# A change to a kernel

A Trainium2 kernel in raw Bass for eight cores. Each change is traced through the code before it is run; then its result is given, and at the end why.

## The inputs

From the reference program:

~~~python
D_MODEL = 1024
BATCH = 8
SEQ = 2048
DEPTH = 1
DEC_BATCH = 128
DEC_SEQ = 1
PAST_LEN = 16384
PAGE_SIZE = 128
D_MIX = D_MODEL
D_A = D_MIX // 2
D_B = D_MIX - D_A
N_HEADS_A = 8
HEAD_DIM_A = D_A // N_HEADS_A
N_GROUPS_B = 8
CHUNK = 128
CONV_W = 3
D_FF = 4 * D_MODEL
N_MOD = 6
D_IN = 2 * D_A + 3 * D_B
EPS = 1e-6
kernel_name = 'hymba_gmlp_shortconv_step'
def setup_inputs(seed: int = 0) -> dict:
    key = jax.random.key(seed)
    ks = jax.random.split(key, 20)
    nrm = lambda k, s: jax.random.normal(k, s, jnp.float32)
    return {
        'x_prompt': nrm(ks[0], (BATCH, SEQ, D_MODEL)),
        'x_sample': nrm(ks[1], (DEC_BATCH, DEC_SEQ, D_MODEL)),
        'c_prompt': nrm(ks[2], (BATCH, D_MODEL)),
        'c_sample': nrm(ks[3], (DEC_BATCH, D_MODEL)),
        'state_conv': nrm(ks[4], (DEPTH, DEC_BATCH, CONV_W - 1, D_B)),
        'g_mix': 1.0 + 0.02 * nrm(ks[5], (DEPTH, D_MODEL)),
        'w_ada': nrm(ks[6], (DEPTH, D_MODEL, N_MOD * D_MODEL)) * D_MODEL ** -0.5,
        'b_ada': 0.02 * nrm(ks[7], (DEPTH, N_MOD * D_MODEL)),
        'w_in': nrm(ks[8], (DEPTH, D_MODEL, D_IN)) * D_MODEL ** -0.5,
        'g_v': 1.0 + 0.02 * nrm(ks[9], (DEPTH, D_A)),
        'w_s': nrm(ks[10], (DEPTH, N_HEADS_A, CHUNK, CHUNK)) * CHUNK ** -0.5,
        'b_s': 1.0 + 0.02 * nrm(ks[11], (DEPTH, N_HEADS_A, CHUNK)),
        'w_conv': nrm(ks[12], (DEPTH, CONV_W, D_B)) * CONV_W ** -0.5,
        'w_out': nrm(ks[13], (DEPTH, D_MIX, D_MODEL)) * D_MIX ** -0.5,
        'g_ffn': 1.0 + 0.02 * nrm(ks[14], (DEPTH, D_MODEL)),
        'w_ff1': nrm(ks[15], (DEPTH, D_MODEL, D_FF)) * D_MODEL ** -0.5,
        'w_ff2': nrm(ks[16], (DEPTH, D_FF, D_MODEL)) * D_FF ** -0.5,
        'g_final': 1.0 + 0.02 * nrm(ks[17], (D_MODEL,)),
    }
~~~

## The kernel

This version passes the check below. Parts that the changes do not touch are left out, as marked.

~~~python
import contextlib
import numpy as np
import concourse.bass as bass
import concourse.mybir as mybir
from concourse.bass_utils import run_bass_kernel_spmd
F32 = mybir.dt.float32
BF16 = mybir.dt.bfloat16
U8 = mybir.dt.uint8
AF = mybir.ActivationFunctionType
ALU = mybir.AluOpType
AX = mybir.AxisListType
NCORES = 8
D = 1024
SEQ = 2048
NS_TOK = 16
DA = 512
DFF = 4096
DIN = 2560
EPS = 1e-6
TILE = 256
ESZ = {F32: 4, BF16: 2, U8: 1}
_DBG = [None]
class Buf:
    __slots__ = ("name", "w", "r")
    def __init__(self, name):
        self.name = name
        self.w = None
        self.r = []
class Sched:
    ENG = ("pe", "act", "dve", "pool", "sp")
    def __init__(self):
        self.ops = {e: [] for e in self.ENG}
        self.cnt = {e: 0 for e in self.ENG}
        self.waited = {e: {} for e in self.ENG}
        self.dma_tot = {}
        self.out_sems = set()
# ... lines 37 to 64 left out
    def _record(self, h, reads, writes):
        for b in writes:
            b.w = h
            b.r = []
        for b in reads:
            b.r.append(h)
    def op(self, e, fn, reads=(), writes=()):
        waits = self._waits(e, reads, writes)
        self.cnt[e] += 1
        h = ("E", e, self.cnt[e])
        self.ops[e].append((waits, fn, ("c_" + e, 1)))
        self._record(h, reads, writes)
        return h
    def dma(self, q, out, in_, reads, writes, sem, is_output=False, noncontig=False, after=()):
        waits = self._waits(q, list(reads) + list(after), writes)
        s = "d_" + sem
        self.dma_tot[s] = self.dma_tot.get(s, 0) + 16
        h = ("D", s, self.dma_tot[s])
        if noncontig:
            fn = lambda eng, o=out, i=in_: eng.dma_start(out=o, in_=i, allow_slow_non_contiguous=True)
        else:
            fn = lambda eng, o=out, i=in_: eng.dma_start(out=o, in_=i)
        self.ops[q].append((waits, fn, (s, 16)))
        self._record(h, reads, writes)
        if is_output:
            self.out_sems.add(s)
        return h
def alias_after(new_bufs, old_bufs):
    hs = []
    for b in old_bufs:
        if b.w is not None:
            hs.append(b.w)
        hs.extend(b.r)
    for nb in new_bufs:
        nb.w = None
        nb.r = list(hs)
def landed(b):
    n = Buf(b.name)
    n.w = b.w
    return n
def bufs(*names):
    return [Buf(n) for n in names]
def build_nc():
    nc = bass.Bass("TRN2", target_bir_lowering=False)
    S = Sched()
    def din(name, shape):
        return nc.dram_tensor(name, shape, F32, kind="ExternalInput").ap()
    def dout(name, shape):
        return nc.dram_tensor(name, shape, F32, kind="ExternalOutput").ap()
# ... lines 114 to 123 left out
    x1_scr = nc.dram_tensor("x1_scr", [SEQ, D], F32).ap()
    mod_scr = nc.dram_tensor("mod_scr", [6, D], F32).ap()
    TOTAL = 212700
    arena = nc.alloc_sbuf_tensor("arena", [128, TOTAL], U8).ap()
    cur = [0]
    def view(off, n, dt):
        return arena[:, off:off + n * ESZ[dt]].bitcast(dt)
    def take(name, n, dt):
        off = (cur[0] + 31) // 32 * 32
        cur[0] = off + n * ESZ[dt]
        assert cur[0] <= TOTAL, (name, cur[0])
        return view(off, n, dt), Buf(name), off
    ff2_off = cur[0]
    win_g = {nm: take("win_" + nm, 8 * 512, BF16) for nm in "uvBCh"}
    w_in_g = {nm: t[0].rearrange("p (k n) -> p k n", k=8) for nm, t in win_g.items()}
    win_b = {nm: t[1] for nm, t in win_g.items()}
    w_out_t, _, _ = take("w_out", 8 * D, BF16)
    w_out_v = w_out_t.rearrange("p (k n) -> p k n", k=8)
    wout_b = bufs("wout0", "wout1")
    zt4, _, _ = take("z", 4 * (TILE + 2), F32)
# ... lines 144 to 150 left out
    ff1_v = [t.rearrange("p (k n) -> p k n", k=8) for t, _, _ in f1w]
    ff1_b = [b for _, b, _ in f1w]
# ... lines 153 to 161 left out
    hT2 = take("hT2", 8 * TILE, BF16)
# ... lines 163 to 167 left out
    bsrow, bsrow_b, _ = take("bsrow", 512, F32)
    bsrow3 = bsrow.rearrange("p (r t) -> p r t", r=4)
    bstmp, bstmp_b, _ = take("bstmp", 512, F32)
    bslo, bslo_b, _ = take("bslo", 512, BF16)
    xS, xS_b, _ = take("xS", 128, F32)
    scS, scS_b, _ = take("scS", 128, F32)
    ind2, ind2_b, _ = take("ind2", 128, F32)
    sc2, sc2_b, _ = take("sc2", 8, F32)
# ... lines 176 to 180 left out
    sqv, sqv_b, _ = take("sqv", DA, F32)
# ... lines 182 to 186 left out
    f1zone_b = [vgs[0][1], vgs[1][1], sqv_b, vn[0][1], vn[1][1], uT[0][1], uT[1][1],
                Csb[0][1], Csb[1][1], accb[0][1], accb[1][1]]
    bT = [take("bT%d" % i, 4 * TILE, BF16) for i in range(3)] + [bT3]
    tmpx = [take("tmpx%d" % i, 512, F32) for i in range(2)]
    X = [take("X%d" % i, D, F32) for i in range(4)] + X45
    tmpA, tmpA_b, tmpA_off = take("tmpA", D, F32)
    cend = cur[0]
    cur[0] = tmpA_off
    wmT, wmT_b, _ = take("wmT", 8 * 128, BF16)
    wmT3 = wmT.rearrange("p (h t) -> p h t", h=8)
    gvB, gvB_b, _ = take("gvB", DA, F32)
    assert cur[0] <= cend
    cur[0] = cend
    bsK, bsK_b, _ = take("bsK", 4 * 128, BF16)
    indK, indK_b, _ = take("indK", 128, BF16)
    vbK, vbK_b, _ = take("vbK", 512, BF16)
    onesK, onesK_b, _ = take("onesK", 128, BF16)
    scw, scw_b, _ = take("scw", 8, F32)
    siluCT, siluCT_b, _ = take("siluCT", 8 * 17, BF16)
    siluCT3 = siluCT.rearrange("p (k t) -> p k t", k=8)
    xbc, xbc_b, _ = take("xbc", 128, F32)
    rowst, rowst_b, _ = take("rowst", 128, F32)
    blk, blk_b, _ = take("blk", 2, F32)
    shT, shT_b, _ = take("shT", 8 * 34, BF16)
    shT3 = shT.rearrange("p (k t) -> p k t", k=8)
    bA, _, _ = take("bA", 16, F32)
    bA_b = {nm: Buf("bA_" + nm) for nm in "uChB"}
    bF, _, _ = take("bF", 32, F32)
    bF_b = bufs("bF0", "bF1")
    hbs = [take("hb%d" % i, D, BF16) for i in range(2)]
    hT = [take("hT%d" % i, 8 * TILE, BF16) for i in range(2)] + [hT2]
    g1B, g1B_b, _ = take("g1B", D, F32)
    gt1B, gt1B_b, _ = take("gt1B", D, F32)
    identb, identb_b, _ = take("identb", 128, BF16)
    identf, identf_b, _ = take("identf", 128, F32)
    ones, ones_b, _ = take("ones", 128, F32)
    cst, cst_b, _ = take("cst", 88, F32)
    mhalf, mhalf_b, _ = take("mhalf", 16, F32)
    modT = []
    for i in range(6):
        t, b, _ = take("modT%d" % i, 8 * 17, F32)
        modT.append((t.rearrange("p (k t) -> p k t", k=8), b))
    stat, _, _ = take("stat", 104, F32)
    stat_b = bufs(*["stat%d" % i for i in range(104)])
    x1sT, x1sT_b, _ = take("x1sT", 128, F32)
    hsT, hsT_b, _ = take("hsT", 8 * 18, BF16)
    hsT3 = hsT.rearrange("p (k t) -> p k t", k=8)
    mixsT, mixsT_b, _ = take("mixsT", 128, BF16)
    mixsT3 = mixsT.rearrange("p (k t) -> p k t", k=8)
    f1Ts, f1Ts_b, f1Ts_off = take("f1Ts", 512, BF16)
    f1Ts3 = f1Ts.rearrange("p (f t) -> p f t", f=32)
    xsT, xsT_b = view(f1Ts_off, 128, F32), Buf("xsT")
    zhist, zhist_b = view(f1Ts_off + 512, 128, F32), Buf("zhist")
    rsS, rsS_b, _ = take("rsS", 16, F32)
    sw = [take("sw%d" % i, 64, F32) for i in range(5)]
    swA, swA_b = view(sw[0][2], 128, F32), [sw[0][1], sw[1][1]]
    swB, swB_b = view(sw[2][2], 128, F32), [sw[2][1], sw[3][1]]
    C_BADA, C_GMIX, C_GFFN, C_GFIN, C_GV, C_CONV = 0, 48, 56, 64, 72, 76
    banks = []
    for b in range(8):
        banks.append((nc.alloc_psum_tensor("ps%d" % b, [128, 512], F32).ap(), Buf("bank%d" % b)))
    bank_i = [0]
    def next_bank():
        b = banks[bank_i[0] % 7]
        bank_i[0] += 1
        return b
    statc = {"row": 0, "v": 0, "s": 0}
    def new_stat(n=1):
        kind, lo, size = {1: ("row", 0, 24), 8: ("v", 24, 48), 16: ("s", 72, 32)}[n]
        c = statc[kind]
        if c + n > size:
            c = 0
        statc[kind] = c + n
        c += lo
        return stat[:, c:c + n], stat_b[c:c + n]
    WIN_COLS = {"u": 0, "v": 512, "B": 1024, "C": 1536, "h": 2048}
    BA_COL = {"u": 0, "C": 4, "h": 8, "B": 12}
# ... lines 264 to 267 left out
    wff2_src = w_ff2.rearrange("(k p) n -> p k n", p=128)
    def mm_group(out, pairs):
        def fn(e):
            ins = None
            n = len(pairs)
            for i, (l, r) in enumerate(pairs):
                ins = e.matmul(out, lhsT=l, rhs=r, start=(i == 0), stop=(i == n - 1))
            return ins
        return fn
    def act(out, in_, func, reads, writes, **kw):
        S.op("act", lambda e: e.activation(out=out, in_=in_, func=func, **kw), reads=reads, writes=writes)
    def tt(eng, out, in0, in1, op, reads, writes):
        S.op(eng, lambda e: e.tensor_tensor(out=out, in0=in0, in1=in1, op=op), reads=reads, writes=writes)
    def stt(out, in0, scalar, in1, op0, op1, reads, writes):
        S.op("dve", lambda e: e.scalar_tensor_tensor(out=out, in0=in0, scalar=scalar, in1=in1, op0=op0, op1=op1),
             reads=reads, writes=writes)
    def load(dst, src, writes, sem, reads=(), after=()):
        S.dma("sp", dst, src, list(reads), writes, sem, after=after)
    ADA_SLOT = {2: 0, 3: 1, 0: 2, 1: 3, 4: 0, 5: 1, 6: 2, 7: 3, 8: 0, 9: 1, 10: 2, 11: 3}
    def ada_dma(q):
        s = ADA_SLOT[q]
        S.dma("pool", ff1_v[s], wada_src[:, :, q * 512:(q + 1) * 512], [], [ff1_b[s]], ff1_b[s].name)
    def ada_cols(q):
        s = ADA_SLOT[q]
        i, hf = q // 2, q % 2
        bk, bkb = next_bank()
        def fn(e):
            ins = None
            for cc in range(4):
                for k in range(8):
                    ins = e.matmul(bk[:, cc * 17:(cc + 1) * 17], lhsT=ff1_v[s][:, k, cc * 128:(cc + 1) * 128],
                                   rhs=siluCT3[:, k, :], start=(k == 0), stop=(k == 7))
            return ins
# ... lines 301 to 304 left out
        if i in (1, 4):
            gcol = C_GMIX if i == 1 else C_GFFN
            stt(m[:, hf * 4:hf * 4 + 4, :], m[:, hf * 4:hf * 4 + 4, :], 1.0,
                cst[:, gcol + hf * 4:gcol + hf * 4 + 4].unsqueeze(2).broadcast_to([128, 4, 17]),
                ALU.add, ALU.mult, [mb, cst_b], [mb])
    def ada_bcast(q, dst, dst_b, col, col_b):
        i, hf = q // 2, q % 2
        m, mb = modT[i]
# ... lines 313 to 315 left out
        bk, bkb = next_bank()
        def fn(e):
            ins = None
            for c in range(4):
                ins = e.matmul(bk[:, c * 128:(c + 1) * 128], lhsT=col4[:, c, :], rhs=identf, start=True, stop=True)
            return ins
# ... lines 322 to 324 left out
    def ada_row(i):
        m, mb = modT[i]
        bk, bkb = next_bank()
        S.op("pe", lambda e: e.transpose(bk[0:8, 0:128], m[:, :, 16], identf), reads=[mb, identf_b], writes=[bkb])
        st, sb = rowst[0:8, :], [rowst_b]
        S.op("dve", lambda e: e.tensor_copy(out=st, in_=bk[0:8, 0:128]), reads=[bkb], writes=sb)
        S.dma("sp", mod_scr[i:i + 1, :].rearrange("o (c n) -> (o c) n", c=8), st, sb, [modrow_b[i]], "modrow%d" % i)
    def bcast_load(i, dst, dst_b):
        load(dst, mod_scr[i:i + 1, :].partition_broadcast(128), [dst_b], dst_b.name, reads=[modrow_b[i]])
    def row_rs(src, src_b, junk, junk_b):
        ss, ss_b = new_stat()
        ms, ms_b = new_stat()
        rs, rs_b = new_stat()
        act(junk, src, AF.Square, [src_b], junk_b + ss_b, accum_out=ss)
        S.op("dve", lambda e: e.tensor_scalar(out=ms, in0=ss, scalar1=1.0 / D, scalar2=EPS, op0=ALU.mult, op1=ALU.add),
             reads=ss_b, writes=ms_b)
        tt("pool", rs, ms, mhalf[:, 0:1], ALU.pow, ms_b + [mhalf_b], rs_b)
        return rs, rs_b
    def n_load(tl, j, after=()):
        xt, xb, _ = X[tl["x"] + j]
        if tl["kind"] == "A":
            load(xt, x_p[tl["row0"] + j * 128: tl["row0"] + (j + 1) * 128, :], [xb], xb.name, after=after)
        else:
            load(xt, x1_scr[tl["row0"] + j * 128: tl["row0"] + (j + 1) * 128, :], [xb], xb.name, reads=[tl["x1b"][j]])
    def n_stats(tl, j):
        xt, xb, _ = X[tl["x"] + j]
        hb, hbb, _ = hbs[j]
        tl.setdefault("rs", {})[j] = row_rs(xt, xb, hb, [hbb])
    def n_mod(tl, j):
        xt, xb, _ = X[tl["x"] + j]
        rs, rs_b = tl["rs"][j]
        hb, hbb, _ = hbs[j]
        stt(hb, xt, rs, g1B, ALU.mult, ALU.mult, [xb, g1B_b] + rs_b, [hbb])
    def sh_split(i, dst3, dst_b, c0):
        m, mb = modT[i]
        S.op("dve", lambda e: e.tensor_copy(out=dst3[:, :, c0], in_=m[:, :, 16]), reads=[mb], writes=dst_b)
        tt("dve", dst3[:, :, c0 + 1], m[:, :, 16], dst3[:, :, c0], ALU.subtract, [mb] + dst_b, dst_b)
    def n_tr(tl, j, k0=0, k1=8):
        hb, hbb, _ = hbs[j]
        ht, htb, _ = hT[tl["h"]]
        bk, bkb = next_bank()
        psb = bk.bitcast(BF16)
        n = k1 - k0
        def fn(e):
            ins = None
            for k in range(k0, k1):
                ins = e.transpose(psb[:, (k - k0) * 128:(k - k0 + 1) * 128], hb[:, k * 128:(k + 1) * 128], identb)
            return ins
        S.op("pe", fn, reads=[hbb, identb_b], writes=[bkb])
        act(ht.rearrange("p (k t) -> p k t", k=8)[:, k0:k1, j * 128:(j + 1) * 128],
            psb[:, 0:n * 128].rearrange("p (k t) -> p k t", k=n), AF.Copy, [bkb], [htb])
    def h3_of(tl):
        ht, htb, _ = hT[tl["h"]]
        return ht.rearrange("p (k t) -> p k t", k=8), htb
    def win_job(tl, nm, c):
        h3, htb = h3_of(tl)
        lo = c * 128
        bk, bkb = next_bank()
        S.op("pe", mm_group(bk[:, 0:TILE], [(w_in_g[nm][:, k, lo:lo + 128], h3[:, k, :]) for k in range(8)]),
             reads=[htb, win_b[nm]], writes=[bkb])
        return bk, bkb
    def win_bias(nm):
        bk, bkb = next_bank()
        def fn(e):
            ins = None
            for c in range(4):
                for k in range(8):
                    ins = e.matmul(bk[:, c * 2:c * 2 + 2], lhsT=w_in_g[nm][:, k, c * 128:(c + 1) * 128], rhs=shT3[:, k, 0:2],
                                   start=(k == 0), stop=(k == 7))
            return ins
        S.op("pe", fn, reads=[shT_b, win_b[nm]], writes=[bkb])
        o = BA_COL[nm]
        S.op("dve", lambda e: e.tensor_reduce(out=bA[:, o:o + 4], in_=bk[:, 0:8].rearrange("p (c t) -> p c t", c=4), axis=AX.X, op=ALU.add),
             reads=[bkb], writes=[bA_b[nm]])
    def v_bias():
        bk, bkb = next_bank()
        S.op("pe", mm_group(bk[0:34, :], [(shT3[:, k, :], w_in_g["v"][:, k, :]) for k in range(8)]), reads=[shT_b, win_b["v"]], writes=[bkb])
        S.op("dve", lambda e: e.tensor_copy(out=vbK[0:34, :], in_=bk[0:34, :]), reads=[bkb], writes=[vbK_b])
        tt("dve", vbK[32:34, :], bk[32:34, :], vbK[32:34, :], ALU.subtract, [bkb, vbK_b], [vbK_b])
    def bcol(nm, c):
        return bA[:, BA_COL[nm] + c:BA_COL[nm] + c + 1]
    def A_u(tl, c):
        ut, ub, _ = uT[tl["i"] % 2]
        bk, bkb = win_job(tl, "u", c)
        act(ut[:, c * TILE:(c + 1) * TILE], bk[:, 0:TILE], AF.Gelu_apprx_tanh, [bkb, bA_b["u"]], [ub], bias=bcol("u", c))
    def A_v(tl, j):
        h3, htb = h3_of(tl)
        vg, vgb, _ = vgs[j]
        bk, bkb = next_bank()
# ... lines 414 to 427 left out
    def A_vn(tl, j):
        vg, vgb, _ = vgs[j]
        vt, vb, _ = vn[j]
        rs, rs_b = tl["vrs"][j]
        tt("dve", vg.rearrange("p (h d) -> p h d", h=8), vg.rearrange("p (h d) -> p h d", h=8),
           rs.unsqueeze(2).broadcast_to([128, 8, 64]), ALU.mult, [vgb] + rs_b, [vgb])
        tt("dve", vt, vg, gvB, ALU.mult, [vgb, gvB_b], [vb])
    ctr = {"tx": 0, "r": 0, "ty": 0}
    def AI(tl):
        return (tl["i"] + 1) % 4
    def A_hist(tl):
        if tl["i"]:
            S.op("dve", lambda e: e.tensor_copy(out=z3[:, :, 0:2], in_=z3[:, :, TILE:TILE + 2]), reads=z_b, writes=z_b)
    def A_ch(tl, c):
        nr = 4 if tl["i"] == 0 else 2
        ct, cb, _ = (Csb + Csb2)[c % nr]
        at, ab, _ = (accb + accb2)[c % nr]
        tl.setdefault("acc", {})[c] = (at, ab)
        zt, zb_ = z3[:, c, :], z_b[c]
        T = TILE
        bkC, bkCb = win_job(tl, "C", c)
        act(ct, bkC[:, 0:T], AF.Identity, [bkCb, bA_b["C"]], [cb], bias=bcol("C", c))
        bkH, bkHb = win_job(tl, "h", c)
        stt(zt[:, 2:2 + T], bkH[:, 0:T], bcol("h", c), ct, ALU.add, ALU.mult, [bkHb, cb, bA_b["h"]], [zb_])
        act(at, zt[:, 0:T], AF.Copy, [zb_, cst_b], [ab], scale=cst[:, C_CONV + c:C_CONV + c + 1])
    def A_b(tl, c):
        bt, bb, _ = bT[AI(tl)]
        at, ab = tl["acc"][c]
        zt, zb_ = z3[:, c, :], z_b[c]
        T = TILE
        bkB, bkBb = win_job(tl, "B", c)
        for jj in (1, 2):
            w = cst[:, C_CONV + 4 * jj + c:C_CONV + 4 * jj + c + 1]
            stt(at, zt[:, jj:jj + T], w, at, ALU.mult, ALU.add, [zb_, ab, cst_b], [ab])
        stt(bt[:, c * T:(c + 1) * T], bkB[:, 0:T], bcol("B", c), at, ALU.add, ALU.mult, [bkBb, ab, bA_b["B"]], [bb])
    def A_spatial(tl, j):
        ut, ub, _ = uT[tl["i"] % 2]
        a_t, a_b, _ = aT[AI(tl)]
        vt, vb, _ = vn[j]
        u3 = ut.rearrange("p (r t) -> p r t", r=4)
        a3 = a_t.rearrange("p (r t) -> p r t", r=4)
        bk, bkb = next_bank()
        def fn(e):
            e.matmul(bk[:, :], lhsT=indK[0:34, :], rhs=bsK[0:34, :], start=True, stop=False, skip_group_check=True)
            ins = None
            for h in range(8):
                p0 = (h % 2) * 64
                ins = e.matmul(bk[p0:p0 + 64, (h // 2) * 128:(h // 2 + 1) * 128], lhsT=vt[:, h * 64:(h + 1) * 64],
                               rhs=wmT3[:, h, :], start=False, stop=(h >= 6), skip_group_check=True)
            return ins
# ... lines 478 to 480 left out
    def A_reload(tl, j):
        xt, xb, _ = X[tl["xr"] + j]
        load(xt, x_p[tl["row0"] + j * 128: tl["row0"] + (j + 1) * 128, :], [xb], xb.name)
    def A_wout(tl, j, n):
        a_t, a_b, _ = aT[AI(tl)]
        b_t, b_b, _ = bT[AI(tl)]
        a3 = a_t.rearrange("p (r t) -> p r t", r=4)
        b3 = b_t.rearrange("p (r t) -> p r t", r=4)
        xt, xb, _ = X[tl["xr"] + j]
        bk, bkb = next_bank()
# ... lines 491 to 493 left out
        tx, tb, _ = tmpx[ctr["tx"] % 2]
        ctr["tx"] += 1
        ns = slice(n * 512, (n + 1) * 512)
        tt("dve", tx, bk[:, :], gt1B[:, ns], ALU.mult, [bkb, gt1B_b], [tb])
        tt("pool", xt[:, ns], tx, xt[:, ns], ALU.add, [tb, xb], [xb])
        if n == 1:
            S.dma("sp", x1_scr[tl["row0"] + j * 128: tl["row0"] + (j + 1) * 128, :], xt, [xb], [tl["x1b"][j]], tl["x1b"][j].name)
    def s3(t, n=8):
        return t.rearrange("p (k t) -> p k t", k=n)
    def s_sq(src, src_b):
        tt("dve", swA, src, src, ALU.mult, [src_b], swA_b)
    def s_rs():
        bk, bkb = next_bank()
        S.op("pe", lambda e: e.matmul(bk[:, 0:128], lhsT=ones, rhs=swA, start=True, stop=True),
             reads=swA_b + [ones_b], writes=[bkb])
        ss, ss_b = new_stat(16)
        ms, ms_b = new_stat(16)
        S.op("dve", lambda e: e.tensor_reduce(out=ss, in_=bk[:, 0:128].rearrange("p (k t) -> p t k", k=8), axis=AX.X, op=ALU.add),
             reads=[bkb], writes=ss_b)
        S.op("dve", lambda e: e.tensor_scalar(out=ms, in0=ss, scalar1=1.0 / D, scalar2=EPS, op0=ALU.mult, op1=ALU.add),
             reads=ss_b, writes=ms_b)
        tt("pool", rsS[:, 0:16], ms, mhalf[:, 0:16], ALU.pow, ms_b + [mhalf_b], [rsS_b])
    def s_mod(src, src_b, isc, ish):
        rsb = rsS[:, 0:16].unsqueeze(1).broadcast_to([128, 8, 16])
        tt("dve", s3(swA), s3(src), rsb, ALU.mult, [src_b, rsS_b], swA_b)
        tt("dve", s3(swA), s3(swA), modT[isc][0][:, :, 0:16], ALU.mult, swA_b + [modT[isc][1]], swA_b)
        tt("dve", hsT3[:, :, 0:16], s3(swA), modT[ish][0][:, :, 0:16], ALU.add, swA_b + [modT[ish][1]], [hsT_b])
        if ish == 3:
            sh_split(3, hsT3, [hsT_b], 16)
    sS = {}
    def s_win(gi):
        nm = "uvChB"[gi]
        if gi == 0:
            sS["win"] = banks[7]
        bk, bkb = sS["win"]
        def fn(e):
            ins = None
            for c in range(4):
                for k in range(8):
                    ins = e.matmul(bk[:, gi * 64 + c * 16:gi * 64 + (c + 1) * 16], lhsT=w_in_g[nm][:, k, c * 128:(c + 1) * 128],
                                   rhs=hsT3[:, k, 0:16], start=(k == 0), stop=(k == 7))
            return ins
        S.op("pe", fn, reads=[hsT_b, win_b[nm]], writes=[bkb])
    def colb(c0):
        return cst[:, c0:c0 + 4].unsqueeze(2).broadcast_to([128, 4, 16])
    def s_out(src_tc, src_b, n, dst):
        bk, bkb = next_bank()
        S.op("pe", lambda e: e.transpose(bk[0:n, 0:128], src_tc, identf), reads=[src_b, identf_b], writes=[bkb])
        S.op("dve", lambda e: e.tensor_copy(out=xout[0:n, :], in_=bk[0:n, 0:128]), reads=[bkb], writes=[xout_b])
        S.dma("sp", dst, xout[0:n, :], [xout_b], [], "xout", is_output=True)
    def s_elem1():
        bk, bkb = sS["win"]
        (u, ub, _), (v, vb, _), (w2, w2b, _), (z, zb_, _), (w4, w4b, _) = sw
# ... lines 547 to 557 left out
    def s_v1():
        v, vb, _ = sw[1]
        w2, w2b, _ = sw[2]
        tt("dve", w2, v, v, ALU.mult, [vb], [w2b])
    def s_v2():
        w2, w2b, _ = sw[2]
        ms, ms_b = rsS[0:64, 2:4], rsS_b
        bk, bkb = next_bank()
        S.op("pe", lambda e: e.matmul(bk[0:64, 0:2], lhsT=w2, rhs=blk, start=True, stop=True), reads=[w2b, blk_b], writes=[bkb])
        S.op("dve", lambda e: e.tensor_scalar(out=ms, in0=bk[0:64, 0:2], scalar1=1.0 / 64, scalar2=EPS, op0=ALU.mult, op1=ALU.add),
             reads=[bkb], writes=[ms_b])
        tt("pool", rsS[0:64, 0:2], ms, mhalf[0:64, 0:2], ALU.pow, [ms_b, mhalf_b], [rsS_b])
    def s_v3():
        S.op("dve", lambda e: e.tensor_copy(out=xbc[0:64, :].rearrange("p (e c) -> p e c", e=2),
                                            in_=rsS[0:64, 0:2].unsqueeze(2).broadcast_to([64, 2, 64])), reads=[rsS_b], writes=[xbc_b])
    def s_v4():
        (u, ub, _), (v, vb, _), (w2, w2b, _), (z, zb_, _), (w4, w4b, _) = sw
        bk, bkb = next_bank()
        S.op("pe", lambda e: e.matmul(bk[:, 0:64], lhsT=xbc[0:64, :], rhs=identf[0:64, 0:64], start=True, stop=True),
             reads=[xbc_b, identf_b], writes=[bkb])
        v_ct = z.rearrange("p (t c) -> p c t", c=4)
        tt("dve", v, v, bk[:, 0:64], ALU.mult, [vb, bkb], [vb])
        tt("dve", v_ct, s3(v, 4), colb(C_GV), ALU.mult, [vb, cst_b], [zb_])
        tt("dve", s3(w4, 4), v_ct, scw[:, 0:4].unsqueeze(2).broadcast_to([128, 4, 16]), ALU.mult, [zb_, scw_b], [w4b])
        tt("dve", s3(w4, 4), s3(w4, 4), scw[:, 4:8].unsqueeze(2).broadcast_to([128, 4, 16]), ALU.add, [w4b, scw_b], [w4b])
        tt("dve", mixsT3[:, 0:4, :], s3(w4, 4), s3(u, 4), ALU.mult, [w4b, ub], [mixsT_b])
    def s_zout(dst):
        z, zb_, _ = sw[3]
        s_out(z, zb_, 64, dst)
    def s_wout():
        bk, bkb = next_bank()
        def fn(e):
            ins = None
            for c in range(8):
                for k in range(8):
                    ins = e.matmul(bk[:, c * 16:(c + 1) * 16], lhsT=w_out_v[:, k, c * 128:(c + 1) * 128], rhs=mixsT3[:, k, :],
                                   start=(k == 0), stop=(k == 7))
            return ins
        S.op("pe", fn, reads=[mixsT_b] + wout_b, writes=[bkb])
        tt("dve", s3(swA), s3(bk[:, 0:128]), modT[2][0][:, :, 0:16], ALU.mult, [bkb, modT[2][1]], swA_b)
        tt("dve", x1sT, swA, xsT, ALU.add, swA_b + [xsT_b], [x1sT_b])
    def s_ff1(part):
        bk, bkb = banks[7]
        def fn(e):
            ins = None
            for f in range(part * 8, part * 8 + 8):
                for k in range(8):
                    ins = e.matmul(bk[:, (f % 16) * 18:(f % 16 + 1) * 18], lhsT=ff1_v[f // 4][:, k, (f % 4) * 128:(f % 4 + 1) * 128],
                                   rhs=hsT3[:, k, :], start=(k == 0), stop=(k == 7))
            return ins
        S.op("pe", fn, reads=[hsT_b] + ff1_b[part * 2:part * 2 + 2], writes=[bkb])
    def s_relu(half):
        bk, bkb = banks[7]
        p3 = bk[:, 0:288].rearrange("p (f t) -> p f t", f=16)
        S.op("dve", lambda e: e.tensor_reduce(out=bF[:, half * 16:half * 16 + 16], in_=p3[:, :, 16:18], axis=AX.X, op=ALU.add),
             reads=[bkb], writes=[bF_b[half]])
        t, tb = view(sw[0][2], 256, F32), swA_b + swB_b
        act(t.rearrange("p (f t) -> p f t", f=16), p3[:, :, 0:16], AF.Relu, [bkb, bF_b[half]], tb)
        tt("dve", f1Ts[:, half * 256:half * 256 + 256], t, t, ALU.mult, tb, [f1Ts_b])
    def s_ff2(part):
        if part == 0:
            sS["ff2"] = banks[7]
        bk, bkb = sS["ff2"]
        def fn(e):
            ins = None
            for c in range(part * 2, part * 2 + 2):
                for k in range(32):
                    ins = e.matmul(bk[:, c * 16:(c + 1) * 16], lhsT=wff2_v[:, k, c * 128:(c + 1) * 128], rhs=f1Ts3[:, k, :],
                                   start=(k == 0), stop=(k == 31))
            return ins
        S.op("pe", fn, reads=[f1Ts_b] + ff2_b, writes=[bkb])
    def s_fin1():
        bk, bkb = sS["ff2"]
        tt("dve", s3(swA), s3(bk[:, 0:128]), modT[5][0][:, :, 0:16], ALU.mult, [bkb, modT[5][1]], swA_b)
        tt("dve", x1sT, swA, x1sT, ALU.add, swA_b + [x1sT_b], [x1sT_b])
        s_sq(x1sT, x1sT_b)
    def s_fin2():
        rsb = rsS[:, 0:16].unsqueeze(1).broadcast_to([128, 8, 16])
        tt("dve", s3(swA), s3(x1sT), rsb, ALU.mult, [x1sT_b, rsS_b], swA_b)
        gf = cst[:, C_GFIN:C_GFIN + 8].unsqueeze(2).broadcast_to([128, 8, 16])
        tt("dve", swB.rearrange("p (t k) -> p k t", k=8), s3(swA), gf, ALU.mult, swA_b + [cst_b], swB_b)
    def s_fin3():
        bk, bkb = next_bank()
        S.op("pe", lambda e: e.transpose(bk[:, 0:128], swB, identf), reads=swB_b + [identf_b], writes=[bkb])
        S.op("dve", lambda e: e.tensor_copy(out=xout, in_=bk[:, 0:128]), reads=[bkb], writes=[xout_b])
        S.dma("sp", y_s.rearrange("t (k n) -> (t k) n", k=8), xout, [xout_b], [], "xout", is_output=True)
    f1T = view(f1_off, 32 * TILE, BF16)
    f3 = f1T.rearrange("p (k t) -> p k t", k=32)
    f1T_b = bufs(*["f1T%d" % f for f in range(32)])
    tmpy = [(view(bT[0][2] + i * 2048, 512, F32), Buf("tmpy%d" % i)) for i in range(2)]
    rr = [(view(bT[0][2] + 4096 + i * 1024, TILE, F32), Buf("r%d" % i)) for i in range(2)]
    gfB, gfB_b = view(tmpx[0][2], D, F32), Buf("gfB")
    wff2_v = view(ff2_off, 32 * D, BF16).rearrange("p (k n) -> p k n", k=32)
    ff2_b = bufs(*["wff2_%d" % i for i in range(8)])
    def ff1_free(p):
        old = {4: slot4_b, 5: slot5_b, 6: slot6_b, 7: slot7_b}
        if p in old:
            alias_after([ff1_b[p]], old[p])
    def ff1_dma(p):
        ff1_free(p)
        S.dma("pool", ff1_v[p], wff1_src[:, :, p * 512:(p + 1) * 512], [], [ff1_b[p]], ff1_b[p].name)
    def ff2_dma(p):
        S.dma("pool", wff2_v[:, p * 4:(p + 1) * 4, :], wff2_src[:, p * 4:(p + 1) * 4, :], [], [ff2_b[p]], ff2_b[p].name)
    def B_ff1(tl, f):
        h3, htb = h3_of(tl)
        bk, bkb = next_bank()
        p, o = f // 4, (f % 4) * 128
        S.op("pe", mm_group(bk[:, 0:TILE], [(ff1_v[p][:, k, o:o + 128], h3[:, k, :]) for k in range(8)]),
             reads=[htb, ff1_b[p]], writes=[bkb])
        rt, rb = rr[ctr["r"] % 2]
        ctr["r"] += 1
        act(rt, bk[:, 0:TILE], AF.Relu, [bkb, bF_b[f // 16]], [rb], bias=bF[:, f:f + 1])
        tt("dve", f3[:, f, :], rt, rt, ALU.mult, [rb], [f1T_b[f]])
    def B_evict(tl, j, n, bk, bkb):
        xt, xb, _ = X[tl["x"] + j]
        ty, tyb = tmpy[ctr["ty"] % 2]
        ctr["ty"] += 1
        ns = slice(n * 512, (n + 1) * 512)
        tt("dve", ty, bk[:, :], gt1B[:, ns], ALU.mult, [bkb, gt1B_b], [tyb])
        tt("dve", xt[:, ns], ty, xt[:, ns], ALU.add, [tyb, xb], [xb])
    def B_final(tl, j):
        xt, xb, _ = X[tl["x"] + j]
        rs, rs_b = row_rs(xt, xb, tmpA, [tmpA_b])
        stt(xt, xt, rs, gfB, ALU.mult, ALU.mult, [xb, gfB_b] + rs_b, [xb])
        S.dma("sp", y_p[tl["row0"] + j * 128: tl["row0"] + (j + 1) * 128, :], xt, [xb], [], xb.name, is_output=True)
    def B_next(nxt, step):
        if nxt is None:
            return
        if step < 2:
            n_mod(nxt, step)
        else:
            n_tr(nxt, 0)
            n_tr(nxt, 1)
    def B_ff2(tl, nxt):
        for j in range(2):
            for n in range(2):
                bk, bkb = next_bank()
                S.op("pe", mm_group(bk[:, :], [(f3[:, k, j * 128:(j + 1) * 128], wff2_v[:, k, n * 512:(n + 1) * 512]) for k in range(32)]),
                     reads=f1T_b + ff2_b, writes=[bkb])
                B_evict(tl, j, n, bk, bkb)
                if (j, n) != (1, 1):
                    B_next(nxt, 2 * j + n)
            B_final(tl, j)
    def B_ff2_last(tl):
        for j in range(2):
# ... lines 703 to 726 left out
            for h in range(2):
                hs = slice(h * 512, (h + 1) * 512)
                stt(xt[:, hs], xt[:, hs], rs, gfB[:, hs], ALU.mult, ALU.mult, [xb, gfB_b] + rs_b, [ob[h]])
                S.dma("sp", y_p[tl["row0"] + j * 128: tl["row0"] + (j + 1) * 128, hs], xt[:, hs], [ob[h]], [], ob[h].name, is_output=True)
    def B_ff2_by_piece(tl, nxt):
        bks = {(j, n): next_bank() for j in range(2) for n in range(2)}
# ... lines 733 to 736 left out
                    def fn(e, bk=bk, j=j, n=n, p=p):
                        ins = None
                        for k in range(p * 4, p * 4 + 4):
                            ins = e.matmul(bk[:, :], lhsT=f3[:, k, j * 128:(j + 1) * 128], rhs=wff2_v[:, k, n * 512:(n + 1) * 512],
                                           start=(k == 0), stop=(k == 31))
                        return ins
                    S.op("pe", fn, reads=f1T_b[p * 4:p * 4 + 4] + [ff2_b[p]], writes=[bkb])
            if 4 <= np_ < 7:
                B_next(nxt, np_ - 4)
        ends = [lambda j=j, n=n: B_evict(tl, j, n, *bks[(j, n)]) for j in range(2) for n in range(2)]
        return ends + [None, lambda: B_final(tl, 0), None, lambda: B_final(tl, 1)]
    NT = SEQ // TILE
    tA = [dict(kind="A", i=i, row0=i * TILE, x=(2 if i in (1, 3) else 0), h=(0, 1, 2, 0, 1, 0, 1, 0)[i], xr=(4, 2, 4, 2, 4, 2, 2, 2)[i],
               x1b=bufs("x1s_%d_0" % i, "x1s_%d_1" % i)) for i in range(NT)]
    tB = [dict(kind="B", i=i, row0=i * TILE, x=(2 * i) % 4, h=(i + 1) % 2, x1b=tA[i]["x1b"]) for i in range(NT)]
    cS, cS_b = vgs[0][0][:, 0:128], vgs[0][1]
    cP, cP_b = vgs[1][0][0:8, 0:128], vgs[1][1]
    st88 = sqv[0:88, 0:128]
    st88_b = bufs(*["st88_%d" % i for i in range(6)])
    wst = view(bT[0][2], 1024, F32)
    wst3 = wst.rearrange("p (h s) -> p h s", h=8)
    wst_b = [bT[0][1], bT[1][1]]
    col, col_b = view(aT[0][2], 512, F32), [aT[0][1]]
    xout, xout_b, _ = take("xout", 128, F32)
    assert cur[0] <= TOTAL
    def ident(t, tb):
        S.op("pool", lambda e: e.memset(t, 0.0), writes=[tb])
        S.op("pool", lambda e: e.affine_select(out=t, in_=t, compare_op=ALU.not_equal, fill=1.0, base=0,
                                               pattern=[[-1, 128]], channel_multiplier=1), reads=[tb], writes=[tb])
    def memset(t, v, tb):
        S.op("pool", lambda e: e.memset(t, v), writes=[tb])
    def win_dma(nm):
        lo = WIN_COLS[nm]
        S.dma("pool", w_in_g[nm], win_src[:, :, lo:lo + 512], [], [win_b[nm]], win_b[nm].name)
    load(cS, c_s.rearrange("t (k n) -> (t k) n", k=8), [cS_b], "cS")
    load(cP, c_p.rearrange("o (k n) -> (o k) n", k=8), [cP_b], "cP")
    for i, (lo, n, src) in enumerate((
            (0, 48, b_ada.rearrange("o (r n) -> (o r) n", n=128)), (48, 8, g_mix.rearrange("o (r n) -> (o r) n", n=128)),
            (56, 8, g_ffn.rearrange("o (r n) -> (o r) n", n=128)), (64, 8, g_final.rearrange("o (r n) -> (o r) n", n=128)),
            (72, 4, g_v.rearrange("o (r n) -> (o r) n", n=128)), (76, 12, w_conv.rearrange("j (c n) -> (j c) n", n=128)))):
# ... lines 777 to 787 left out
    for nm in "vChB":
# ... lines 789 to 798 left out
    bk, bkb = next_bank()
    def tr_c(e, bk=bk):
        e.transpose(bk[:, 0:128], cS, identf)
        return e.transpose(bk[:, 128:136], cP, identf[0:8, 0:8])
# ... lines 803 to 834 left out
        n_load(tA[1], j, after=[q1_in])
    for j in range(2):
        n_load(tA[2], j, after=[win_b["u"]])
# ... lines 838 to 854 left out
    def setup_spatial_pe():
        for half in range(2):
            bk, bkb = next_bank()
            def fn(e, bk=bk, half=half):
                ins = None
                for hh in range(4):
                    ins = e.transpose(bk[:, hh * 128:(hh + 1) * 128], wst3[:, half * 4 + hh, :], identf)
                return ins
            S.op("pe", fn, reads=wst_b + [identf_b], writes=[bkb])
            act(wmT[:, half * 512:(half + 1) * 512], bk[:, :], AF.Copy, [bkb], [wmT_b])
        bk, bkb = next_bank()
# ... lines 866 to 868 left out
    def setup_sample():
        bk3, bk3b = next_bank()
        S.op("pe", lambda e: e.transpose(bk3[:, 0:128], xS, identf), reads=[xS_b, identf_b], writes=[bk3b])
        S.op("dve", lambda e: e.tensor_copy(out=s3(xsT), in_=bk3[:, 0:128].rearrange("p (t k) -> p k t", k=8)), reads=[bk3b], writes=[xsT_b])
        bk4, bk4b = next_bank()
        S.op("pe", lambda e: e.transpose(bk4[:, 0:128], scS, identf), reads=[scS_b, identf_b], writes=[bk4b])
        S.op("dve", lambda e: e.tensor_copy(out=zhist.rearrange("p (j t) -> p j t", j=8), in_=bk4[:, 0:128].rearrange("p (t j) -> p j t", j=8)),
             reads=[bk4b], writes=[zhist_b])
# ... lines 877 to 932 left out
    def conv(tl, at_0=None, at_1=None, at_2=None, at_3=None):
        def do(fs):
            for f in fs or ():
                f()
# ... lines 937 to 956 left out
    def ex():
        if pending:
            f = pending.pop(0)
            if f is not None:
                f()
    def wout(w):
        for j in range(2):
            for n in range(2):
                A_wout(w, j, n)
    def reload(w):
        for j in range(2):
            A_reload(w, j)
    def steady(i, mid, end, nxt, nn):
        tl = tA[i]
        for j in range(2):
            n_mod(nxt, j)
        for j in range(2):
            A_v(tl, j)
        if mid is not None:
            reload(mid)
        if nn is not None and nn["kind"] == "B":
            bcast_load(4, g1B, g1B_b)
        for j in range(2):
            if nn is not None:
                n_load(nn, j)
        ex()
        for c in range(4):
            A_u(tl, c)
        for j in range(2):
            A_vn(tl, j)
        if end is not None:
            reload(end)
        if i == NT - 1:
            for p, nm in ((0, "u"), (1, "v")):
                alias_after([ff2_b[p]], [win_b[nm]])
                ff2_dma(p)
        ex()
        if mid is not None:
            wout(mid)
        ex()
        conv(tl, [lambda: n_tr(nxt, 0)], [lambda: n_tr(nxt, 1), ex],
             [(lambda: n_stats(nn, 0)) if nn is not None else ex],
             [lambda: A_spatial(tl, 0), lambda: A_spatial(tl, 1)])
        if nn is not None:
            n_stats(nn, 1)
        ex()
        if end is not None:
            wout(end)
    def ada_job(q, *dmas):
        def f():
            ada_cols(q)
            for d in dmas:
                d()
        return f
    D1 = lambda p: (lambda: ff1_dma(p))
    DA_ = lambda q: (lambda: ada_dma(q))
    pending.extend([
        lambda: (ada_row(2), bcast_load(2, gt1B, gt1B_b), s_sq(xsT, xsT_b)),
        ada_job(6, DA_(10)),
        lambda: s_rs(),
        ada_job(7, DA_(11)),
        lambda: s_mod(xsT, xsT_b, 1, 0),
        ada_job(8, D1(0)),
        lambda: [s_win(g) for g in range(2)],
# ... lines 1021 to 1024 left out
        lambda: (ada_job(10, D1(2))(), s_v3()),
        lambda: s_zout(ncs[:, 512:1024].rearrange("t (c n) -> t c n", c=4)),
        lambda: (ada_job(11, D1(3))(), s_v4()),
        lambda: ada_row(5),
        lambda: s_wout(),
        lambda: (s_zout(nvs.rearrange("t (c n) -> t c n", c=4)), s_sq(x1sT, x1sT_b)),
        lambda: s_rs(),
        lambda: ff1_dma(4),
        lambda: s_mod(x1sT, x1sT_b, 4, 3),
        lambda: s_ff1(0),
        lambda: (s_ff1(1), alias_after([f1Ts_b], [xsT_b, zhist_b]), s_relu(0)),
        lambda: ff1_dma(6),
    ])
    steady(3, None, tA[0], tA[4], tA[5])
    steady(4, tA[1], tA[2], tA[5], tA[6])
    steady(5, tA[3], tA[4], tA[6], tA[7])
    steady(6, tA[5], None, tA[7], tB[0])
    steady(7, tA[6], None, tB[0], None)
    for p, nm in ((3, "C"), (4, "h"), (2, "B")):
        alias_after([ff2_b[p]], [win_b[nm]])
        ff2_dma(p)
    reload(tA[7])
    alias_after(f1T_b, f1zone_b)
    alias_after([b for _, b in rr], [b for _, b, _ in bT[0:3]])
    for f in range(4):
        B_ff1(tB[0], f)
    wout(tA[7])
    alias_after(ff2_b[5:7], wout_b)
    hst = view(sw[4][2], 8, F32)
    S.op("dve", lambda e: e.tensor_copy(out=hst.rearrange("p (j c) -> p c j", j=2), in_=z3[:, :, TILE:TILE + 2]), reads=z_b, writes=[sw[4][1]])
    alias_after([ff2_b[7]], z_b + [b for _, b, _ in aT])
    for p in range(5, 8):
        ff2_dma(p)
    alias_after([b for _, b in tmpy], [b for _, b, _ in bT[0:3]])
    alias_after([gfB_b], [b for _, b, _ in tmpx])
    alias_after([tmpA_b], [wmT_b, gvB_b])
    bcast_load(5, gt1B, gt1B_b)
    load(gfB, g_final.partition_broadcast(128), [gfB_b], "gfB")
    def ncp_out():
        bk5, bk5b = next_bank()
        S.op("pe", lambda e: e.transpose(bk5[0:8, 0:128], hst, identf), reads=[sw[4][1], identf_b], writes=[bk5b])
        S.op("dve", lambda e: e.tensor_copy(out=xout[0:8, :], in_=bk5[0:8, 0:128]), reads=[bk5b], writes=[xout_b])
        S.dma("sp", ncp.rearrange("j (c n) -> (j c) n", c=4), xout[0:8, :], [xout_b], [], "xout", is_output=True)
    d2d_b = Buf("d2d")
    S.dma("sp", ncs[:, 0:512], sconv[:, 512:1024], [], [d2d_b], "d2d", is_output=True)
    s_jobs = {(0, 6): ncp_out, (0, 9): lambda: s_ff1(2), (0, 13): lambda: (s_ff1(3), s_relu(1)),
              (1, 3): lambda: s_ff2(0), (1, 8): lambda: s_ff2(1), (1, 13): lambda: s_ff2(2), (1, 18): lambda: (s_ff2(3), s_fin1()),
              (1, 23): lambda: s_rs(), (1, 29): lambda: s_fin2(), (2, 5): lambda: s_fin3()}
    ends = []
    for i, tl in enumerate(tB):
        nxt = tB[i + 1] if i + 1 < NT else None
        for f in range(4 if i == 0 else 0, 32):
            if ends:
                g = ends.pop(0)
                if g is not None:
# ... lines 1080 to 1083 left out
            B_ff1(tl, f)
            if (i, f) in s_jobs:
                s_jobs[(i, f)]()
        if nxt is not None:
            n_stats(nxt, 0)
# ... lines 1089 to 1099 left out
        for waits, fn, inc in S.ops[e]:
# ... lines 1101 to 1103 left out
    with contextlib.ExitStack() as es:
        sems = {n: es.enter_context(nc.semaphore(n)) for n in sorted(sem_names)}
        block = es.enter_context(nc.Block())
        def replay(name, eng, final=False):
            for waits, fn, inc in S.ops[name]:
                for s, v in waits:
                    eng.wait_ge(sems[s], v)
                ins = fn(eng)
                ins.then_inc(sems[inc[0]], inc[1])
            if final:
                for s in sorted(S.out_sems):
                    eng.wait_ge(sems[s], S.dma_tot[s])
        @block.tensor
        def _(eng):
            replay("pe", eng)
        @block.scalar
        def _(eng):
            replay("act", eng)
        @block.vector
        def _(eng):
            replay("dve", eng)
        @block.gpsimd
        def _(eng):
            replay("pool", eng)
        @block.sync
        def _(eng):
            replay("sp", eng, final=True)
    return nc
_NC = [None]
# ... lines 1133 to 1163 left out
~~~

## The check

Each version is built for the chip and then run in the instruction-level simulator with its race detector on. The run must end, and the outputs must be finite and agree with the reference within bounds. A version can fail by a data race, a semaphore race, a deadlock, NaN or inf, wrong values, a read of memory that it has not written, or a refusal by the build. The simulator fills memory that was never written with NaN and refuses most reads of bytes that still belong to an earlier tile.

## Change 1, to the kernel above

~~~diff
--- before.py
+++ after.py
@@ -205,16 +205,16 @@
     siluCT, siluCT_b, _ = take("siluCT", 8 * 17, BF16)
     siluCT3 = siluCT.rearrange("p (k t) -> p k t", k=8)
     xbc, xbc_b, _ = take("xbc", 128, F32)
-    rowst, rowst_b, _ = take("rowst", 128, F32)
+    rowst, rowst_b = xbc, xbc_b
     blk, blk_b, _ = take("blk", 2, F32)
     shT, shT_b, _ = take("shT", 8 * 34, BF16)
     shT3 = shT.rearrange("p (k t) -> p k t", k=8)
     bA, _, _ = take("bA", 16, F32)
     bA_b = {nm: Buf("bA_" + nm) for nm in "uChB"}
     bF, _, _ = take("bF", 32, F32)
-    bF_b = bufs("bF0", "bF1")
+    bF_b = bufs(*["bF%d" % f for f in range(32)])
     hbs = [take("hb%d" % i, D, BF16) for i in range(2)]
-    hT = [take("hT%d" % i, 8 * TILE, BF16) for i in range(2)] + [hT2]
+    hT = [take("hT%d" % i, 8 * (TILE + 18 * i), BF16) for i in range(2)] + [hT2]
     g1B, g1B_b, _ = take("g1B", D, F32)
     gt1B, gt1B_b, _ = take("gt1B", D, F32)
     identb, identb_b, _ = take("identb", 128, BF16)
@@ -229,7 +229,7 @@
     stat, _, _ = take("stat", 104, F32)
     stat_b = bufs(*["stat%d" % i for i in range(104)])
     x1sT, x1sT_b, _ = take("x1sT", 128, F32)
-    hsT, hsT_b, _ = take("hsT", 8 * 18, BF16)
+    hsT, hsT_b, _ = take("hsT", 8 * 16, BF16)
     hsT3 = hsT.rearrange("p (k t) -> p k t", k=8)
     mixsT, mixsT_b, _ = take("mixsT", 128, BF16)
     mixsT3 = mixsT.rearrange("p (k t) -> p k t", k=8)
@@ -371,16 +371,16 @@
                 ins = e.transpose(psb[:, (k - k0) * 128:(k - k0 + 1) * 128], hb[:, k * 128:(k + 1) * 128], identb)
             return ins
         S.op("pe", fn, reads=[hbb, identb_b], writes=[bkb])
-        act(ht.rearrange("p (k t) -> p k t", k=8)[:, k0:k1, j * 128:(j + 1) * 128],
+        act(h3_of(tl)[0][:, k0:k1, j * 128:(j + 1) * 128],
             psb[:, 0:n * 128].rearrange("p (k t) -> p k t", k=n), AF.Copy, [bkb], [htb])
     def h3_of(tl):
         ht, htb, _ = hT[tl["h"]]
-        return ht.rearrange("p (k t) -> p k t", k=8), htb
+        return ht[:, 0:8 * tl["w"]].rearrange("p (k t) -> p k t", k=8), htb
     def win_job(tl, nm, c):
         h3, htb = h3_of(tl)
         lo = c * 128
         bk, bkb = next_bank()
-        S.op("pe", mm_group(bk[:, 0:TILE], [(w_in_g[nm][:, k, lo:lo + 128], h3[:, k, :]) for k in range(8)]),
+        S.op("pe", mm_group(bk[:, 0:TILE], [(w_in_g[nm][:, k, lo:lo + 128], h3[:, k, 0:TILE]) for k in range(8)]),
              reads=[htb, win_b[nm]], writes=[bkb])
         return bk, bkb
     def win_bias(nm):
@@ -517,9 +517,14 @@
         rsb = rsS[:, 0:16].unsqueeze(1).broadcast_to([128, 8, 16])
         tt("dve", s3(swA), s3(src), rsb, ALU.mult, [src_b, rsS_b], swA_b)
         tt("dve", s3(swA), s3(swA), modT[isc][0][:, :, 0:16], ALU.mult, swA_b + [modT[isc][1]], swA_b)
-        tt("dve", hsT3[:, :, 0:16], s3(swA), modT[ish][0][:, :, 0:16], ALU.add, swA_b + [modT[ish][1]], [hsT_b])
+        if ish == 0:
+            dst, dst_b = hsT3, hsT_b
+        else:
+            dst, dst_b = h3_of(tB[0])
+            dst = dst[:, :, TILE:TILE + 18]
+        tt("dve", dst[:, :, 0:16], s3(swA), modT[ish][0][:, :, 0:16], ALU.add, swA_b + [modT[ish][1]], [dst_b])
         if ish == 3:
-            sh_split(3, hsT3, [hsT_b], 16)
+            sh_split(3, dst, [dst_b], 16)
     sS = {}
     def s_win(gi):
         nm = "uvChB"[gi]
@@ -596,24 +601,8 @@
         S.op("pe", fn, reads=[mixsT_b] + wout_b, writes=[bkb])
         tt("dve", s3(swA), s3(bk[:, 0:128]), modT[2][0][:, :, 0:16], ALU.mult, [bkb, modT[2][1]], swA_b)
         tt("dve", x1sT, swA, xsT, ALU.add, swA_b + [xsT_b], [x1sT_b])
-    def s_ff1(part):
-        bk, bkb = banks[7]
-        def fn(e):
-            ins = None
-            for f in range(part * 8, part * 8 + 8):
-                for k in range(8):
-                    ins = e.matmul(bk[:, (f % 16) * 18:(f % 16 + 1) * 18], lhsT=ff1_v[f // 4][:, k, (f % 4) * 128:(f % 4 + 1) * 128],
-                                   rhs=hsT3[:, k, :], start=(k == 0), stop=(k == 7))
-            return ins
-        S.op("pe", fn, reads=[hsT_b] + ff1_b[part * 2:part * 2 + 2], writes=[bkb])
-    def s_relu(half):
-        bk, bkb = banks[7]
-        p3 = bk[:, 0:288].rearrange("p (f t) -> p f t", f=16)
-        S.op("dve", lambda e: e.tensor_reduce(out=bF[:, half * 16:half * 16 + 16], in_=p3[:, :, 16:18], axis=AX.X, op=ALU.add),
-             reads=[bkb], writes=[bF_b[half]])
-        t, tb = view(sw[0][2], 256, F32), swA_b + swB_b
-        act(t.rearrange("p (f t) -> p f t", f=16), p3[:, :, 0:16], AF.Relu, [bkb, bF_b[half]], tb)
-        tt("dve", f1Ts[:, half * 256:half * 256 + 256], t, t, ALU.mult, tb, [f1Ts_b])
+    def s_relu():
+        tt("dve", f1Ts, tmpA[:, 0:512], tmpA[:, 0:512], ALU.mult, [tmpA_b], [f1Ts_b])
     def s_ff2(part):
         if part == 0:
             sS["ff2"] = banks[7]
@@ -662,11 +651,17 @@
         h3, htb = h3_of(tl)
         bk, bkb = next_bank()
         p, o = f // 4, (f % 4) * 128
-        S.op("pe", mm_group(bk[:, 0:TILE], [(ff1_v[p][:, k, o:o + 128], h3[:, k, :]) for k in range(8)]),
+        w = tl["w"]
+        S.op("pe", mm_group(bk[:, 0:w], [(ff1_v[p][:, k, o:o + 128], h3[:, k, 0:w]) for k in range(8)]),
              reads=[htb, ff1_b[p]], writes=[bkb])
+        if w > TILE:
+            S.op("dve", lambda e: e.tensor_reduce(out=bF[:, f:f + 1], in_=bk[:, TILE + 16:TILE + 18], axis=AX.X, op=ALU.add),
+                 reads=[bkb], writes=[bF_b[f]])
         rt, rb = rr[ctr["r"] % 2]
         ctr["r"] += 1
-        act(rt, bk[:, 0:TILE], AF.Relu, [bkb, bF_b[f // 16]], [rb], bias=bF[:, f:f + 1])
+        act(rt, bk[:, 0:TILE], AF.Relu, [bkb, bF_b[f]], [rb], bias=bF[:, f:f + 1])
+        if w > TILE:
+            act(tmpA[:, f * 16:f * 16 + 16], bk[:, TILE:TILE + 16], AF.Relu, [bkb], [tmpA_b])
         tt("dve", f3[:, f, :], rt, rt, ALU.mult, [rb], [f1T_b[f]])
     def B_evict(tl, j, n, bk, bkb):
         xt, xb, _ = X[tl["x"] + j]
@@ -746,9 +741,9 @@
         ends = [lambda j=j, n=n: B_evict(tl, j, n, *bks[(j, n)]) for j in range(2) for n in range(2)]
         return ends + [None, lambda: B_final(tl, 0), None, lambda: B_final(tl, 1)]
     NT = SEQ // TILE
-    tA = [dict(kind="A", i=i, row0=i * TILE, x=(2 if i in (1, 3) else 0), h=(0, 1, 2, 0, 1, 0, 1, 0)[i], xr=(4, 2, 4, 2, 4, 2, 2, 2)[i],
+    tA = [dict(kind="A", i=i, w=TILE, row0=i * TILE, x=(2 if i in (1, 3) else 0), h=(0, 1, 2, 0, 1, 0, 1, 0)[i], xr=(4, 2, 4, 2, 4, 2, 2, 2)[i],
                x1b=bufs("x1s_%d_0" % i, "x1s_%d_1" % i)) for i in range(NT)]
-    tB = [dict(kind="B", i=i, row0=i * TILE, x=(2 * i) % 4, h=(i + 1) % 2, x1b=tA[i]["x1b"]) for i in range(NT)]
+    tB = [dict(kind="B", i=i, w=(TILE + 18 if i == 0 else TILE), row0=i * TILE, x=(2 * i) % 4, h=(i + 1) % 2, x1b=tA[i]["x1b"]) for i in range(NT)]
     cS, cS_b = vgs[0][0][:, 0:128], vgs[0][1]
     cP, cP_b = vgs[1][0][0:8, 0:128], vgs[1][1]
     st88 = sqv[0:88, 0:128]
@@ -1031,8 +1026,7 @@
         lambda: s_rs(),
         lambda: ff1_dma(4),
         lambda: s_mod(x1sT, x1sT_b, 4, 3),
-        lambda: s_ff1(0),
-        lambda: (s_ff1(1), alias_after([f1Ts_b], [xsT_b, zhist_b]), s_relu(0)),
+        None, None,
         lambda: ff1_dma(6),
     ])
     steady(3, None, tA[0], tA[4], tA[5])
@@ -1045,6 +1039,8 @@
         ff2_dma(p)
     reload(tA[7])
     alias_after(f1T_b, f1zone_b)
+    alias_after([tmpA_b], [wmT_b, gvB_b])
+    alias_after([f1Ts_b], [xsT_b, zhist_b])
     alias_after([b for _, b in rr], [b for _, b, _ in bT[0:3]])
     for f in range(4):
         B_ff1(tB[0], f)
@@ -1057,7 +1053,6 @@
         ff2_dma(p)
     alias_after([b for _, b in tmpy], [b for _, b, _ in bT[0:3]])
     alias_after([gfB_b], [b for _, b, _ in tmpx])
-    alias_after([tmpA_b], [wmT_b, gvB_b])
     bcast_load(5, gt1B, gt1B_b)
     load(gfB, g_final.partition_broadcast(128), [gfB_b], "gfB")
     def ncp_out():
@@ -1067,7 +1062,7 @@
         S.dma("sp", ncp.rearrange("j (c n) -> (j c) n", c=4), xout[0:8, :], [xout_b], [], "xout", is_output=True)
     d2d_b = Buf("d2d")
     S.dma("sp", ncs[:, 0:512], sconv[:, 512:1024], [], [d2d_b], "d2d", is_output=True)
-    s_jobs = {(0, 6): ncp_out, (0, 9): lambda: s_ff1(2), (0, 13): lambda: (s_ff1(3), s_relu(1)),
+    s_jobs = {(0, 6): ncp_out, (0, 31): s_relu,
               (1, 3): lambda: s_ff2(0), (1, 8): lambda: s_ff2(1), (1, 13): lambda: s_ff2(2), (1, 18): lambda: (s_ff2(3), s_fin1()),
               (1, 23): lambda: s_rs(), (1, 29): lambda: s_fin2(), (2, 5): lambda: s_fin3()}
     ends = []
~~~

### Trace

1. The diff, hunk by hunk.
- `rowst, rowst_b = xbc, xbc_b`: 512 bytes of SBUF and one `Buf` are shared.
- `bF_b` grows from 2 to 32 Bufs.
- `hT[1]` becomes `8 * (256 + 18)` = 2192 bf16 elements.
- `hsT` shrinks from 144 to 128 elements.
- `h3_of` uses the width `tl["w"]`, `n_tr` takes its view from it, and `win_job` is held to `0:TILE`.
- `s_mod` with `ish == 3` writes columns 256 to 273 of `hT[1]`.
- `s_ff1` is gone. `s_relu` squares `tmpA[:, 0:512]` into `f1Ts`.
- `B_ff1` runs 274 columns for `tB[0]`, with a reduce into `bF[:, f]` and a second ACT into `tmpA`.
- `tA` and `tB` gain `w`.
- Two pending entries become `None, None`.
- The `tmpA_b` and `f1Ts_b` aliases move ahead of the first `B_ff1`.
- `s_jobs` loses the two `s_ff1` entries and gains `(0, 31): s_relu`.

2. Space. `rowst` gives back 512 bytes, `hsT` 32, and `hT[1]` takes 288. The sum shrinks by 256 bytes, and 4384 = 137 * 32 keeps the alignment. Nothing here can trip the `TOTAL` assert.

3. Does sharing `xbc` with `rowst` destroy a live value? `s_v3` writes `xbc[0:64]` in the entry with `ada_job(10, ...)`. The next entry is `s_zout`, and the one after is `(ada_job(11, ...)(), s_v4())`, whose matmul reads `xbc[0:64]`. `ada_row(5)` follows as its own entry. No `ada_row` stands between the write and the read. `ada_row` writes rows 0:8 under `xbc_b`, and its DMA reads `sb = [rowst_b]`, the same Buf. A row written before `s_v3` is therefore fenced: the DVE copy must wait for the DMA's full count. Could that wait close a cycle? Every handle is recorded before its waiter and each queue replays in record order, so all waits point backwards.

4. Layout of `hT[1]`. `tA[1]`, `tA[4]` and `tA[6]` have `h=1` and `w=256`, so `ht[:, 0:2048]` has k stride 256. `tB[0]` has `(0+1)%2 = 1` and `w=274`, stride 274, total 2192. The sample columns for k=0 are elements 256 to 273, which in a `w=256` tile are k=1, t=0..17. A write by `s_mod` while `tA[6]` is live would spoil that tile. The moment of the pop decides.

5. Counting pops. `steady` with `nn` set calls `ex()` after the loads, before `wout(mid)`, after it, in `at_1`, and after `n_stats(nn, 1)`: five. `steady(7)` has `nn` None and makes six. Counting one entry per omitted line 1021 to 1024, the list is: 1 row 2, 2 ada 6, 3 rs, 4 ada 7, 5 mod, 6 ada 8, 7 win, 8 to 11 omitted, 12 ada 10, 13 zout, 14 ada 11, 15 row 5, 16 wout, 17 zout, 18 rs, 19 `ff1_dma(4)`, 20 `s_mod(..., 4, 3)`, 21 and 22 None, 23 `ff1_dma(6)`. Tile 3 pops 1 to 5, tile 4 6 to 10, tile 5 11 to 15, tile 6 16 to 20. Entry 20 is thus the last `ex()` of `steady(6)`, after `conv(tl, ...)`.

6. At that point `A_v`, `A_u` and the C, h and B jobs of `tA[6]` are recorded as readers of `htb`. The DVE write names `[dst_b]`, the same Buf, so it waits for them. The margin is a single pop on the early side: one fewer entry would put the write inside tile 6's `conv`. Lines 1021 to 1024 and part of `conv` are left out, so this count rests on their shape. Entries left over from earlier tiles would only delay the write. A delay is harmless: in `steady(7)` the transposes of `tB[0]` write columns 0:256 at stride 274, disjoint from 256:274, and the 26 pops end before `B_ff1(tB[0], 0)`.

7. Is every one of the 274 columns written before the matmul? `n_tr(nxt, 0)` and `n_tr(nxt, 1)` fill 0:128 and 128:256 through `h3_of(tl)[0][:, k0:k1, ...]`. `s_mod` fills 256:272, and `sh_split(3, dst, [dst_b], 16)` fills 272 and 273. `modT[3]` comes from q=6 and 7, `modT[4]` from 8 and presumably 9 in the omitted lines; the old entry needed the same. `tB` is bound before the closure is called. `s_win` reads `hsT3[:, k, 0:16]`, which fits 16 columns.

8. `B_ff1` for f=0, 15 and 31. The group writes `bk[:, 0:274]`, 1096 bytes, inside a 2 KiB bank. The Trainium skill (PSUM) says that two different engines on one bank and quadrant at the same time collide, reads against reads included. Here DVE reads columns 272:274 and ACT reads 0:256. The first ACT lists `bF_b[f]`, which the reduce has just written, so it starts after the DVE read. The second ACT, on 256:272, is behind it on the strict-FIFO ACT queue, and so also later than the reduce. The DVE square reads `rt` only. Seven banks later the matmul waits for the readers of `bkb`. The reduce has shape [128, 2] to [128, 1] in fp32, a legal form for DVE.

9. Values. The prompt columns take the bias, hi plus lo of the shift. The sample columns already contain their shift, so the second Relu without bias matches the removed `s_relu`, which also passed none. For tiles 1 to 7, `bF[:, f]` is reused under `bF_b[f]`.

10. `tmpA` overlaps `wmT` (bytes 0 to 2047) and `gvB`. The ACT for f writes `f*16 : f*16+16`; f=0 gives 0:16, f=31 gives 496:512, all over `wmT`. The alias collects the accesses of `wmT_b` and `gvB_b` after `steady(7)`, whose `A_spatial` and `A_vn` are the last users, and before the first `B_ff1`. The later alias is removed, so the handles gained by f=0..3 are not wiped. The read list of `A_spatial` is left out, but the handover relies on the same Bufs.

11. Does another user of `tmpA` cut in before `s_relu`? `B_final(tB[0], ...)` writes it as junk, but only after the ff1 loop. `(0, 31)` runs right after `B_ff1(tl, 31)`, so all 512 columns are written and read first, and the junk write waits on `tmpA_b`.

12. `f1Ts` overlaps `xsT` and `zhist`. Their last reads are in the sample mixing part, before `s_wout` ends. The alias now follows all steady tiles. `f1Ts3` has t=16 per f, equal to the `tmpA` layout, and `s_ff2(0)` at `(1, 3)` reads it later.

13. Removed work. Bank 7 loses the `s_ff1` groups; `s_win` and `s_ff2` remain under `bank7`. The `swA` and `swB` scratch of the old relu has no other consumer waiting for it. `hT[1]` returns for `tB[2]` at `w=256`, after the recorded reads of `tB[0]`.

14. Weighing. No fault was met. The riskiest new access is the `s_mod` write into `hT[1]`; it is closed by the final `ex()` of `steady(6)` standing after `conv(tl, ...)`, with `[dst_b]` as its fence. The omitted pending lines leave a small doubt. The forecast is a pass.

Verdict before the run: it passes the check (chance of passing: 88 in 100).

### Result

The version passed the check. It also gave the right result on a Trainium2 chip.

## Why change 1 passed

A near version failed with a data race:

~~~text
RaceCondition: Single-core race (core 0)
WRITE(arena) without proper synchronization with prior op READ(arena) which is PE instruction #2302, but this WRITE is only synchronized with PE instructions through #2261. The current op is SDMA packets on SWDGE queue 0 (qPoolDynamic) engines 0,1,2,3,4,5,6,7,8,9,10,11,12,13,14,15 (#26 on engine 0).
Prior Instruction I-2592 :  PE Matmult out=[dt.float32@ps6_set:[[512, 128], [1, 512]]] in=[dt.bfloat16@arena_set+20992:[[106350, 128], [1, 512]], dt.bfloat16@arena_set+58384:[[106350, 128], [1, 128]]] start_tensor_calc=True stop_tensor_calc=False tile_size=(128, 128) tile_position=(0, 0) 
[cut]
~~~

From that version to this one:

~~~diff
--- before.py
+++ after.py
@@ -1027,4 +1027,5 @@
         lambda: ff1_dma(4),
         lambda: s_mod(x1sT, x1sT_b, 4, 3),
+        None, None,
         lambda: ff1_dma(6),
     ])
~~~

The easiest place to break is the pair of pending entries that held `s_ff1(0)` and `s_ff1(1)`. `ff1_dma(6)` calls `alias_after([ff1_b[p]], old[p])`, which copies the readers recorded so far. A read recorded later under the old Bufs never reaches that DMA's waits. This rule is in the code.

Counting one entry per left-out line, `ff1_dma(6)` is entry 23. `steady` pops 5 entries for each of tiles 3 to 6, so it is the third pop of `steady(7)`, just after `wout(mid)` with `mid = tA[6]`. `None, None` keeps it there. Without them it becomes entry 21, the first pop, before `wout(tA[6])` is recorded.

The near version's message fits. The writer is a DMA on `qPoolDynamic`, the prior reader a PE matmul. Its 512-wide operand starts at element 20992. Five `win_` blocks of 4096 end at 20480, where `w_out` starts, so this is k=0, n=1 of `A_wout`. The other operand, at 58384, is likely `aT[3]`, since `AI(tA[6])` is 3. That it lies in slot 6 is likely too: `slot6_b` is not printed. PE had been waited for only through #2261, the read is #2302.

The trace in hindsight. The forecast was right. Step 5 has the deciding count: 20 entries popped by the end of `steady(6)`, `ff1_dma(6)` at 23; both recount correctly. The trace never used it for that DMA. It did not ask which reads `ff1_free(6)` must see, and step 14 named the `s_mod` write into `hT[1]` as the riskiest access instead. That closure is valid, but the sensitive order was `wout(tA[6])` before entry 23. Steps 5 and 6 rested on the left-out pending lines and part of `conv`, step 10 on `A_spatial`. The near failure and the pass together fit four or five left-out entries, so the assumed four is consistent but not proven; the check and the chip result agree with the layout of 274 columns.

To carry over. When jobs are removed from a list popped at fixed places, recount where each later entry lands, and check that every `alias_after` still runs after the last recorded read of the old buffers' bytes that the new buffer covers.
